# Column-quartered final down projection for the last expert, with a split last weight load, split result copies and a reworked final combine

A Trainium2 kernel in raw Bass, reviewed for correctness before it was run.

## The reference

~~~python
import math
import jax, jax.numpy as jnp
from jax import lax
import numpy as np
D_MODEL = 1024
BATCH = 1
SEQ = 256
DEPTH = 1
N_META = 16
CONV_W = D_MODEL // 2
CONV_GROUPS = 8
LRU_W = D_MODEL // 2
LRU_HEADS = 8
D_MIX = CONV_W + LRU_W
D_IN = 2 * CONV_W + 2 * LRU_W
CONV_K = 31
LRU_CONV_K = 4
RG_C = 8.0
N_EXPERTS = 32
TOP_K = 4
D_EXPERT = D_MODEL
SWIGLU_ALPHA = 1.702
SWIGLU_LIMIT = 7.0
NORM_EPS = 1e-6
LN_EPS = 1e-5
kernel_name = "hymba_conformer_rglru_moe_block"
def rms_norm(x, g):
    x32 = x.astype(jnp.float32)
    y = x32 * lax.rsqrt(jnp.mean(x32 * x32, axis=-1, keepdims=True) + NORM_EPS)
    return (y * g.astype(jnp.float32)).astype(x.dtype)
def layer_norm(x, g, b):
    x32 = x.astype(jnp.float32)
    mu = jnp.mean(x32, axis=-1, keepdims=True)
    xc = x32 - mu
    y = xc * lax.rsqrt(jnp.mean(xc * xc, axis=-1, keepdims=True) + LN_EPS)
    return (y * g.astype(jnp.float32) + b.astype(jnp.float32)).astype(x.dtype)
def causal_depthwise_conv(x, w, b):
    k = w.shape[0]
    xp = jnp.pad(x, ((0, 0), (k - 1, 0), (0, 0)))
    y = lax.conv_general_dilated(
        xp, w[:, None, :].astype(x.dtype), window_strides=(1,), padding="VALID",
        dimension_numbers=("NWC", "WIO", "NWC"), feature_group_count=x.shape[-1])
    return y + b.astype(x.dtype)
def conformer_conv_group(val, gate, dw_w, dw_b, ln_g, ln_b):
    u = val * jax.nn.sigmoid(gate)
    u = causal_depthwise_conv(u, dw_w, dw_b)
    u = layer_norm(u, ln_g, ln_b)
    return jax.nn.silu(u)
def _lru_combine(left, right):
    a1, b1 = left
    a2, b2 = right
    return a1 * a2, a2 * b1 + b2
def rg_lru(x, w_a, b_a, w_x, b_x, lam):
    bsz, t, c = x.shape
    xh = x.reshape(bsz, t, LRU_HEADS, c // LRU_HEADS)
    r = jax.nn.sigmoid(jnp.einsum("bthi,hij->bthj", xh, w_a).reshape(bsz, t, c) + b_a)
    i = jax.nn.sigmoid(jnp.einsum("bthi,hij->bthj", xh, w_x).reshape(bsz, t, c) + b_x)
    r32 = r.astype(jnp.float32)
    log_a = -RG_C * r32 * jax.nn.softplus(-lam.astype(jnp.float32))
    a = jnp.exp(log_a)
    mult = jnp.sqrt(-jnp.expm1(2.0 * log_a))
    is_start = (jnp.arange(t) == 0)[None, :, None]
    mult = jnp.where(is_start, 1.0, mult)
    bterm = mult * (i.astype(jnp.float32) * x.astype(jnp.float32))
    _, h = lax.associative_scan(_lru_combine, (a, bterm), axis=1)
    return h.astype(x.dtype)
def griffin_group(xin, gin, conv_w, conv_b, w_a, b_a, w_x, b_x, lam):
    y = jax.nn.gelu(gin, approximate=True)
    u = causal_depthwise_conv(xin, conv_w, conv_b)
    u = rg_lru(u, w_a, b_a, w_x, b_x, lam)
    return u * y
def moe_ffn(u, w_router, b_router, w_gu, b_gu, w_down, b_down):
    bsz, t, d = u.shape
    tok = u.reshape(bsz * t, d)
    logits = (tok @ w_router + b_router).astype(jnp.float32)
    vals, idx = lax.top_k(logits, TOP_K)
    wts = jax.nn.softmax(vals, axis=-1)
    gates = jnp.einsum("nk,nke->ne", wts, jax.nn.one_hot(idx, N_EXPERTS, dtype=jnp.float32))
    gates = gates.astype(tok.dtype)
    def expert_step(acc, xs):
        wgu, bgu, wd, bd, g = xs
        hgu = tok @ wgu + bgu
        x_glu = jnp.minimum(hgu[:, 0::2], SWIGLU_LIMIT)
        x_lin = jnp.clip(hgu[:, 1::2], -SWIGLU_LIMIT, SWIGLU_LIMIT)
        act = x_glu * jax.nn.sigmoid(SWIGLU_ALPHA * x_glu) * (x_lin + 1.0)
        out = act @ wd + bd
        return acc + g[:, None] * out, None
    acc, _ = lax.scan(expert_step, jnp.zeros_like(tok), (w_gu, b_gu, w_down, b_down, gates.T))
    return acc.reshape(bsz, t, d)
def setup_inputs(seed: int = 0) -> dict:
    key = jax.random.key(seed)
    ks = jax.random.split(key, 24)
    f32 = jnp.float32
    L = DEPTH
    nrm = lambda k, shape, fan_in: jax.random.normal(k, shape, f32) * (fan_in ** -0.5)
    small = lambda k, shape, s=0.02: jax.random.normal(k, shape, f32) * s
    blk = LRU_W // LRU_HEADS
    u = jax.random.uniform(ks[14], (L, LRU_W), f32, 0.9, 0.999)
    a0 = u ** (1.0 / RG_C)
    lam = jnp.log(a0) - jnp.log1p(-a0)
    return {
        "x": jax.random.normal(ks[0], (BATCH, SEQ, D_MODEL), f32),
        "meta_tokens": jax.random.normal(ks[1], (N_META, D_MODEL), f32),
        "g_mix": 1.0 + small(ks[2], (L, D_MODEL)),
        "w_in": nrm(ks[3], (L, D_MODEL, D_IN), D_MODEL),
        "conv_dw_w": nrm(ks[4], (L, CONV_K, CONV_W), CONV_K),
        "conv_dw_b": small(ks[5], (L, CONV_W)),
        "conv_ln_g": 1.0 + small(ks[6], (L, CONV_W)),
        "conv_ln_b": small(ks[7], (L, CONV_W)),
        "lru_conv_w": nrm(ks[8], (L, LRU_CONV_K, LRU_W), LRU_CONV_K),
        "lru_conv_b": small(ks[9], (L, LRU_W)),
        "lru_wa": nrm(ks[10], (L, LRU_HEADS, blk, blk), blk),
        "lru_ba": small(ks[11], (L, LRU_W)),
        "lru_wx": nrm(ks[12], (L, LRU_HEADS, blk, blk), blk),
        "lru_bx": small(ks[13], (L, LRU_W)),
        "lru_lambda": lam,
        "w_out": nrm(ks[15], (L, D_MIX, D_MODEL), D_MIX),
        "g_ffn": 1.0 + small(ks[16], (L, D_MODEL)),
        "w_router": nrm(ks[17], (L, D_MODEL, N_EXPERTS), D_MODEL),
        "b_router": small(ks[18], (L, N_EXPERTS), 0.01),
        "w_gate_up": nrm(ks[19], (L, N_EXPERTS, D_MODEL, 2 * D_EXPERT), D_MODEL),
        "b_gate_up": small(ks[20], (L, N_EXPERTS, 2 * D_EXPERT)),
        "w_down": nrm(ks[21], (L, N_EXPERTS, D_EXPERT, D_MODEL), D_EXPERT),
        "b_down": small(ks[22], (L, N_EXPERTS, D_MODEL)),
        "g_final": 1.0 + small(ks[23], (D_MODEL,)),
    }
def reference(x, meta_tokens, g_mix, w_in, conv_dw_w, conv_dw_b, conv_ln_g, conv_ln_b,
              lru_conv_w, lru_conv_b, lru_wa, lru_ba, lru_wx, lru_bx, lru_lambda, w_out,
              g_ffn, w_router, b_router, w_gate_up, b_gate_up, w_down, b_down, g_final):
    bsz = x.shape[0]
    meta = jnp.broadcast_to(meta_tokens[None].astype(x.dtype), (bsz, N_META, D_MODEL))
    h = jnp.concatenate([meta, x], axis=1)
    for l in range(DEPTH):
        u = rms_norm(h, g_mix[l])
        z = u @ w_in[l]
        c_val, c_gate, r_x, r_gate = jnp.split(
            z, [CONV_W, 2 * CONV_W, 2 * CONV_W + LRU_W], axis=-1)
        conv_out = conformer_conv_group(c_val, c_gate, conv_dw_w[l], conv_dw_b[l],
                                        conv_ln_g[l], conv_ln_b[l])
        lru_out = griffin_group(r_x, r_gate, lru_conv_w[l], lru_conv_b[l], lru_wa[l], lru_ba[l],
                                lru_wx[l], lru_bx[l], lru_lambda[l])
        mix = jnp.concatenate([conv_out, lru_out], axis=-1)
        h = h + mix @ w_out[l]
        u = rms_norm(h, g_ffn[l])
        h = h + moe_ffn(u, w_router[l], b_router[l], w_gate_up[l], b_gate_up[l],
                        w_down[l], b_down[l])
    h = rms_norm(h, g_final)
    return h[:, N_META:]
_drawn_inputs = setup_inputs
def setup_inputs(seed=0):
    import zlib
    import numpy as np
    out = dict(_drawn_inputs(seed))
    spreads = {}
    factors = {'lru_ba': 14.985, 'lru_bx': 10.75, 'b_gate_up': 5.563, 'b_down': 6.398, 'g_final': 8.45}
    for name, (base, spread) in spreads.items():
        noise = np.random.default_rng([zlib.crc32(name.encode()), seed]).standard_normal(out[name].shape)
        drawn = base * np.exp(spread * noise) if base else spread * noise
        out[name] = __import__('jax').numpy.asarray(drawn.astype(out[name].dtype))
    for name, factor in factors.items():
        out[name] = (out[name] * factor).astype(out[name].dtype)
    return out
~~~

## The kernel before

This version passed the check below.

Parts that the change does not touch are left out, as marked.

~~~python
import concourse.bass as bass
from concourse import mybir
from concourse.alu_op_type import AluOpType as ALU
from contextlib import ExitStack
import numpy as np
f32 = mybir.dt.float32
bf16 = mybir.dt.bfloat16
i32 = mybir.dt.int32
ACT = mybir.ActivationFunctionType
AX = mybir.AxisListType
P = 128
D = 1024
KD = D // P
META = 16
SEQ = 256
T = META + SEQ
TT = SEQ // P
CW = 512
CC = CW // P
TAPS = 31
POOL_TAPS = (9, 10, 10, 11)
PROD = 4
LTAPS = 4
NE = 32
TOPK = 4
F2 = 2 * D
SLOTS = 64
EXTRA = SEQ // SLOTS - 1
CAND = EXTRA * NE
XCOLS = 16
ITEMS = NE + XCOLS
TURN = 10
LIST = 7
FINE = 6
SP_EXP, SP_DONE = 3, 24
NEG_EPS, LN_EPS = 1e-6, 1e-5
V_CW, V_CB, V_LG, V_LB, V_LW, V_LCB, V_BA, V_BX = 0, 31, 32, 33, 34, 38, 39, 40
NV = 41
NG = 2 * KD
GP = 4
PK = KD // GP
C_ID, C_TRI, C_SLOT = 0, P, 2 * P
C_TRI96 = 3 * P
C_RR = C_TRI96 + CAND
C_THRB = C_RR + P
C_SEL = C_THRB + P
C_IOTA = C_SEL + NE + 1
C_EID = C_IOTA + XCOLS
C_THRC = C_EID + 1
C_COLS = C_THRC + 1
# ... lines 51 to 66 left out
def build(nc, x, meta, g_mix, w_in, cdw, cdb, clg, clb, lcw, lcb, lwa, lba, lwx, lbx, lam,
          w_out, g_ffn, w_router, b_router, w_gu, b_gu, w_dn, b_dn, g_final, const, out):
    ctx = ExitStack()
    with ctx:
        def sb(name, cols, dt=f32):
            return ctx.enter_context(nc.sbuf_tensor(name, [P, cols], dt))
        def sem(name):
            return ctx.enter_context(nc.semaphore(name))
        gu_ring = ctx.enter_context(nc.sbuf_tensor("gu_ring", [P, 2, KD, F2], f32))
        dn_odd = ctx.enter_context(nc.sbuf_tensor("dn_odd", [P, KD // 2, D], f32))
        dn_ring = ctx.enter_context(nc.sbuf_tensor("dn_ring", [P, KD, D], f32))
        xh = ctx.enter_context(nc.sbuf_tensor("xh", [P, TT, D], f32))
# ... lines 79 to 87 left out
        wr = ctx.enter_context(nc.sbuf_tensor("wr", [P, KD, NE], f32))
# ... lines 89 to 196 left out
        pair = [ctx.enter_context(nc.psum_tensor(f"bank{i}", [P, 1024], f32)) for i in range(2)]
        bank = [pair[i // 2][:, 512 * (i % 2):512 * (i % 2) + 512] for i in range(4)]
        bank += [ctx.enter_context(nc.psum_tensor(f"bank{i}", [P, 512], f32)) for i in range(4, 8)]
# ... lines 200 to 239 left out
        yc_ok, mean_ps, xc_ok, sq2_ok, var_ps = (sem(n) for n in ("yc_ok", "mean_ps", "xc_ok", "sq2_ok", "var_ps"))
        lns_ok, yn_ok = sem("lns_ok"), sem("yn_ok")
        mixc_ok, mixl_ok, h_ps, h_ok = sem("mixc_ok"), sem("mixl_ok"), sem("h_ps"), sem("h_ok")
        hsq_ok, lgp_ps, lgT_ok, lgn_ps = sem("hsq_ok"), sem("lgp_ps"), sem("lgT_ok"), sem("lgn_ps")
        rt2_ok, rinv2_ok, back_ps, xn_ok = sem("rt2_ok"), sem("rinv2_ok"), sem("back_ps"), sem("xn_ok")
        ex_in, ex_ok, mask_ok, pos_ps = sem("ex_in"), sem("ex_ok"), sem("mask_ok"), sem("pos_ps")
        x_dve, x_pe, fx_ok, q_ok = sem("x_dve"), sem("x_pe"), sem("fx_ok"), sem("q_ok")
        oh_ok, gath_ps, xg_ok = sem("oh_ok"), sem("gath_ps"), sem("xg_ok")
        xgc_ok, xgT_ps = sem("xgc_ok"), sem("xgT_ps")
        first_ps, first_ok, sqs_ok = sem("first_ps"), sem("first_ok"), sem("sqs_ok")
        glu_ok, gu_read, sg_ok, act_ok = sem("glu_ok"), sem("gu_read"), sem("sg_ok"), sem("act_ok")
        gT_ps, gT_ok, aT_ps, aT_ok = sem("gT_ps"), sem("gT_ok"), sem("aT_ps"), sem("aT_ok")
        y_ps, y_ok = sem("y_ps"), sem("y_ok")
        tail_in, gfin_in, fin_dve, fin_sq, fin_ev, bd_ps, ms3_ok, rt3_ok, inv3_ok, out_ok, out_act, out_done = (
            sem(n) for n in ("tail_in", "gfin_in", "fin_dve", "fin_sq", "fin_ev", "bd_ps", "ms3_ok", "rt3_ok", "inv3_ok",
                             "out_ok", "out_act", "out_done"))
        w_in_v = w_in[0].rearrange("(k p) (b c n) -> p k b c n", p=P, b=4, c=CC)
        w_out_v = w_out[0].rearrange("(k p) n -> p k n", p=P)
        gu_v = w_gu[0].rearrange("e (p k) n -> e p (k n)", p=P)
        dn_v = w_dn[0].rearrange("e (h p k) n -> e h p (k n)", h=2, p=P)
        def gu_slot(s, j):
            return gu_ring[:, s, PK * j:PK * (j + 1), :].rearrange("p k n -> p (k n)")
        def gu_rows(e, j):
            return gu_v[e, :, PK * F2 * j:PK * F2 * (j + 1)]
        def gu_half(s, j):
            return gu_ring[:, s, 4 * j:4 * j + 4, :].rearrange("p k n -> p (k n)")
        def gu_half_rows(e, j):
            return gu_v[e, :, 4 * F2 * j:4 * F2 * (j + 1)]
        def dn_head(e):
            return dn_v[e, 0]
        def head_slot(odd):
            return (dn_odd[:, :, :] if odd else dn_ring[:, 0:4, :]).rearrange("p k n -> p (k n)")
        def head_part(odd, a, b):
            return (dn_odd if odd else dn_ring)[:, a:b, :].rearrange("p k n -> p (k n)")
        def head_rows(e, a, b):
            return dn_v[e, 0, :, D * a:D * b]
        def quarter_slot(j):
            return dn_ring[:, 4 + 2 * j:6 + 2 * j, :].rearrange("p k n -> p (k n)")
        def quarter_rows(e, j):
            return dn_v[e, 1, :, 2 * D * j:2 * D * (j + 1)]
        def half_slot():
            return dn_ring[:, 4:8, :].rearrange("p k n -> p (k n)")
        vec_rows = [(V_CW, TAPS, cdw[0]), (V_CB, 1, cdb), (V_LG, 1, clg), (V_LB, 1, clb), (V_LW, LTAPS, lcw[0]),
                    (V_LCB, 1, lcb), (V_BA, 1, lba), (V_BX, 1, lbx)]
        block = ctx.enter_context(nc.Block())
        @block.sync
        def _(sp):
# ... lines 287 to 299 left out
            for j in range(4):
                sp.dma_start(dn_ring[:, 2 * j:2 * j + 2, :], w_out_v[:, 2 * j:2 * j + 2, :]).then_inc(wout_in[j], 16)
            sp.dma_start(cst[:, P:], const[:, P:]).then_inc(cst_in, 16)
            sp.wait_ge(bd_zero, 1)
# ... lines 304 to 311 left out
            for b in range(2):
                sp.dma_start(tails[64 + 32 * b:96 + 32 * b, :], b_dn[0, :, 512 * b:512 * b + 512]).then_inc(tail_in, 16)
            sp.dma_start(gfin_rows, g_final.rearrange("(b n) -> b n", b=2)).then_inc(gfin_in, 16)
            def gu_quarters(s, e, free):
                for j in range(GP):
                    sp.wait_ge(gu_used[s], free[j])
                    sp.dma_start(gu_slot(s, j), gu_rows(e, j)).then_inc(gu_in[s][j], 16)
            def gu_single_rows(e):
                for j in range(GP):
                    k = PK * j
                    sp.wait_ge(row_used, j + 1)
                    sp.dma_start(gu_ring[:, 1, k, :], gu_v[e, :, F2 * k:F2 * (k + 1)]).then_inc(row_in[j], 16)
                    sp.wait_ge(gu_used[1], j + 1)
                    sp.dma_start(gu_ring[:, 1, k + 1, :], gu_v[e, :, F2 * (k + 1):F2 * (k + 2)]).then_inc(gu_in[1][j], 16)
# ... lines 326 to 328 left out
            def gu_load(s, e, done):
                for j in range(2):
                    gu_part(s, e, done, j)
            def head(e, odd, earlier):
                sp.wait_ge(dn_used, earlier * 2 + 1)
                sp.dma_start(head_slot(odd), dn_head(e)).then_inc(head_in[odd], 16)
            def tail_quarter(e, j, done):
                if j:
                    sp.wait_ge(y_ps, done + 1)
                else:
                    sp.wait_ge(dn_used, done * 2 + 2)
                sp.dma_start(quarter_slot(j), quarter_rows(e, j)).then_inc(tail_q[j], 16)
            def tail_quarters(e, done):
                tail_quarter(e, 0, done)
                tail_quarter(e, 1, done)
            def tail(e, done):
                sp.wait_ge(y_ps, done + 1)
                sp.dma_start(half_slot(), dn_v[e, 1]).then_inc(half_in, 16)
            for j in range(GP):
                if j == GP - 1:
# ... lines 349 to 352 left out
            sp.wait_ge(z_ps, 1)
            sp.dma_start(head_slot(1), dn_head(1)).then_inc(head_in[1], 16)
            def second_load(j):
                sp.dma_start(gu_slot(0, j), gu_rows(1, j)).then_inc(gu_in[0][j], 16)
            def first_tail(j):
                if j == 0:
                    sp.wait_ge(wout_used, 3)
                else:
                    sp.wait_ge(h_ps, KD)
                sp.dma_start(quarter_slot(j), quarter_rows(0, j)).then_inc(tail_q[j], 16)
            sp.wait_ge(z_ps, CC + 2)
            second_load(2)
            sp.wait_ge(z_ps, KD)
            second_load(3)
            sp.dma_start(reg2[:, 0:2 * D], quarter_rows(1, 0)).then_inc(tail_q[0], 16)
            sp.wait_ge(wout_used, 2)
            sp.dma_start(head_slot(0), dn_head(0)).then_inc(head_in[0], 16)
            sp.wait_ge(mixl_ok, CC)
            second_load(0)
# ... lines 372 to 422 left out
            gu_quarters(0, NE - 1, (NE + 1, NE + 1, NE + 2, NE + 2))
            sp.wait_ge(dn_used, (NE - 4) * 2 + 1)
            sp.dma_start(head_part(0, 0, 2), head_rows(NE - 2, 0, 2)).then_inc(row_in[0], 16)
            sp.dma_start(head_part(0, 2, 4), head_rows(NE - 2, 2, 4)).then_inc(head_in[0], 16)
            tail_quarters(NE - 2, NE - 3)
            sp.wait_ge(dn_used, (NE - 3) * 2 + 1)
            sp.dma_start(head_part(1, 0, 1), head_rows(NE - 1, 0, 1)).then_inc(row_in[1], 16)
            sp.dma_start(head_part(1, 1, 2), head_rows(NE - 1, 1, 2)).then_inc(row_in[2], 16)
            sp.dma_start(head_part(1, 2, 4), head_rows(NE - 1, 2, 4)).then_inc(head_in[1], 16)
            sp.wait_ge(dn_used, (NE - 2) * 2 + 2)
            sp.dma_start(quarter_slot(0), quarter_rows(NE - 1, 0)).then_inc(tail_q[0], 16)
            sp.wait_ge(y_ps, NE - 1)
            for j in range(2):
                sp.dma_start(dn_ring[:, 6 + j, :], dn_v[NE - 1, 1, :, D * (2 + j):D * (3 + j)]).then_inc(last_in[j], 16)
            sp.wait_ge(q_ok, 1)
            n_x = sp.value_load(qi[0:1, XCOLS:XCOLS + 1], min_val=0, max_val=XCOLS - 1)
            with sp.If(n_x > 0):
                with sp.Fori(0, n_x) as q:
                    e = sp.value_load(qi[0:1, bass.ds(q, 1)], min_val=0, max_val=NE - 1)
                    gu_load(0, e, q + (NE // 2 - 1))
                    head(e, 0, q + (NE - 1))
                    tail(e, q + (NE - 1))
            for i, (t, b) in enumerate(((0, 0), (0, 1), (1, 1))):
                h = slice(512 * b, 512 * b + 512)
                sp.wait_ge(out_ok, i + 1)
                sp.dma_start(out[0, t * P:(t + 1) * P, h], outb[:, t, h]).then_inc(out_done, 16)
            sp.wait_ge(out_done, 32 * TT)
        @block.gpsimd
        def _(pool):
            G = nc.gpsimd
# ... lines 453 to 458 left out
            after(G.tensor_scalar(spt[3], lamc, -1.0, 0.0, ALU.mult, ALU.max))
            after(G.tensor_scalar(spt[2], lamc, 0.0, None, ALU.max))
            after(G.tensor_tensor(spt[0], spt[3], spt[2], ALU.add))
            pool.wait_ge(xT_ps, KD)
# ... lines 463 to 481 left out
            for c in range(CC):
                pool.wait_ge(tap_act, 3 * c - 1 if c else 1)
                for i in range(POOL_TAPS[c]):
                    pool.wait_ge(prod_act, n + 1)
# ... lines 486 to 498 left out
        def _(act):
# ... lines 500 to 527 left out
            def gate_sigmoid(c):
# ... lines 529 to 531 left out
                else:
                    act.wait_ge(sq0_ok, 4)
                nc.scalar.activation(sig, bank[2 * (c % 2) + 1][:, 0:T] if c else gate0, ACT.Sigmoid).then_inc(zg_act, 1)
            def first_tap(c, k, out):
                src = gpad[:, c, META + k:META + k + SEQ]
# ... lines 537 to 622 left out
            def gather_copy(n):
                act.wait_ge(gath_ps, n)
                nc.scalar.activation(xgn, tb[:, :], ACT.Copy).then_inc(xgc_ok, 1)
            def expert(n):
                act.wait_ge(glu_ok, n + 1)
                nc.scalar.activation(sigm, xglu, ACT.Sigmoid, scale=1.702).then_inc(sg_ok, 1)
                gather_copy(n + 1)
                act.wait_ge(gT_ps, n + 1)
                nc.scalar.activation(gT, gub[1][:, 0:SEQ], ACT.Copy).then_inc(gT_ok, 1)
                act.wait_ge(aT_ps, n + 1)
                nc.scalar.activation(actT, gub[0][:, :], ACT.Copy).then_inc(aT_ok, 1)
                act.wait_ge(y_ps, n + 1)
                nc.scalar.activation(yv, db[:, :], ACT.Copy).then_inc(y_ok, 1)
            expert(0)
            with act.Fori(1, NE - 2) as n:
# ... lines 638 to 641 left out
            def gates_copy(n):
                act.wait_ge(gT_ps, n + 1)
                nc.scalar.activation(gT, gub[1][:, 0:SEQ], ACT.Copy).then_inc(gT_ok, 1)
            def act_copy(n):
                act.wait_ge(aT_ps, n + 1)
                nc.scalar.activation(actT, gub[0][:, :], ACT.Copy).then_inc(aT_ok, 1)
            sigmoid(NE - 2)
            gather_copy(NE - 1)
# ... lines 650 to 652 left out
            act.wait_ge(aT_ps, NE)
            nc.scalar.activation(last_actT, gub[0][:, :], ACT.Copy).then_inc(aT_ok, 1)
            act.wait_ge(y_ps, NE - 1)
            nc.scalar.activation(yv, db[:, :], ACT.Copy).then_inc(y_ok, 1)
            gates_copy(NE - 1)
            act.wait_ge(q_ok, 1)
            n_x = act.value_load(qi[0:1, XCOLS:XCOLS + 1], min_val=0, max_val=XCOLS - 1)
            with act.If(n_x > 0):
                gather_copy(NE)
                with act.Fori(0, n_x) as q:
                    expert(q + NE)
            nc.scalar.activation(tiny[:, 38:39], tiny[:, 39:40], ACT.Sqrt)
            def square(t):
                nc.scalar.activation(sqb[:, t, :], pair[t][:, :], ACT.Square, accum_out=ssq3[:, t:t + 1]).then_inc(fin_sq, 1)
            def root(t):
                act.wait_ge(fin_sq, t + 1)
                nc.scalar.activation(rstd3[:, t:t + 1], ssq3[:, t:t + 1], ACT.Sqrt, scale=1.0 / D, bias=eps_col).then_inc(rt3_ok, 1)
            act.wait_ge(bd_ps, 2)
            square(0)
            root(0)
            act.wait_ge(bd_ps, 4)
            act.wait_ge(fin_ev, 1)
            square(1)
            root(1)
            act.wait_ge(inv3_ok, 2)
            nc.scalar.activation(outb[:, 1, 0:512], outb[:, 1, 0:512], ACT.Copy, scale=rstd3[:, 1:2]).then_inc(out_act, 1)
            act.wait_ge(out_act, 1)
            act.dma_start(out[0, P:2 * P, 0:512], outb[:, 1, 0:512]).then_inc(out_done, 16)
        @block.vector
        def _(v):
            step = [0]
            def link(ins):
                step[0] += 1
                ins.then_inc(dv, 1)
                v.wait_ge(dv, step[0])
            def mark(ins):
                step[0] += 1
                ins.then_inc(dv, 1)
                return step[0]
            V = nc.vector
            V.memset(tiny[:, 36:40], 1.0)
# ... lines 694 to 705 left out
            def scaled_x(k):
                v.wait_ge(xT_ps, k + 1)
                V.tensor_scalar(xg[:, k, :], bank[k][:, 0:T], gcol(k), None, ALU.mult).then_inc(xT_dve, 1)
            def raw_x(k):
                V.tensor_copy(xT[:, k, :], bank[k][:, 0:T]).then_inc(xT_dve, 1)
# ... lines 711 to 720 left out
            V.tensor_scalar(dg[:, 0, :], ident, rstd[:, 0:1], None, ALU.mult)
            V.tensor_scalar(dg[:, 1, :], ident, rstd[:, 1:2], None, ALU.mult).then_inc(dg_ok, 1)
            for k in (2, 4, 6):
                raw_x(k)
# ... lines 725 to 751 left out
            def taps(c, first, count):
                for k in range(first, first + count):
                    v.wait_ge(dv, last[k % 2])
                    a = tap_sum(c, k % 2)
                    last[k % 2] = mark(V.scalar_tensor_tensor(a, gpad[:, c, META + k:META + k + SEQ], col(V_CW + k, c), a, ALU.mult, ALU.add))
            def merge(c):
# ... lines 758 to 761 left out
                if c:
                    V.tensor_tensor(lnr, yc[:, 0, :] if c == 1 else lnr, yc[:, c, :], ALU.add).then_inc(yc_ok, 1)
                    v.wait_ge(yc_ok, c)
            glu(0)
# ... lines 766 to 817 left out
            for c in range(1, CC):
                v.wait_ge(sq2_ok, c + 1)
                V.tensor_tensor(lnr, lnsq[:, 0, :] if c == 1 else lnr, lnsq[:, c, :], ALU.add).then_inc(sqs_ok, 1)
                v.wait_ge(sqs_ok, c)
            lru_conv(2)
# ... lines 823 to 847 left out
            def select(n):
                V.tensor_scalar(selb, ones[:, 0:SLOTS], selt[:, bass.ds(n, 1)], None, ALU.mult).then_inc(selb_ok, 1)
            select(0)
            v.wait_ge(lgp_ps, 4)
# ... lines 852 to 873 left out
            def gathered(n):
                v.wait_ge(xgT_ps, n + 1)
                V.tensor_tensor(xgT[:, :, :], tb[:, :].rearrange("p (k s) -> p k s", k=KD),
                                gffn[:, :].unsqueeze(2).to_broadcast([P, KD, SLOTS]), ALU.mult).then_inc(xg_ok, 1)
            def first_gathered(i):
                k = 2 * i
# ... lines 880 to 891 left out
            def over_64():
                v.wait_ge(x_pe, 1)
                V.tensor_scalar(fx[c9, 0:1], db[c9, 0:1], cst[c9, C_THRC:C_THRC + 1], None, ALU.is_gt).then_inc(x_dve, 1)
            def list_places():
                v.wait_ge(x_pe, 2)
                V.tensor_copy(fx[c9, 1:2], db[c9, 1:2]).then_inc(fx_ok, 1)
                v.wait_ge(fx_ok, 1)
                V.tensor_scalar(sel96, cst[c9, C_IOTA:C_IOTA + XCOLS], fx[c9, 1:2], fx[c9, 0:1], ALU.is_equal, ALU.mult).then_inc(x_dve, 1)
            base = step[0]
            def expert(n, s, freed, between=None, more=True):
                if more:
                    one_hot(n + 1)
# ... lines 904 to 937 left out
            def list_copies():
                v.wait_ge(x_pe, 3)
                V.tensor_copy(postT, tb[0:NE, 0:SEQ])
                V.tensor_copy(gateT[64:128, :], tb[64:128, SEQ:2 * SEQ])
                V.tensor_copy(sel32, db[0:NE, 0:XCOLS])
                V.tensor_copy(sel32b, db[top32, 0:XCOLS])
                V.tensor_copy(selt[:, NE:], db[:, XCOLS:2 * XCOLS])
                V.tensor_copy(qi[0:1, :], db[0:1, 2 * XCOLS:3 * XCOLS + 1]).then_inc(x_dve, 1)
            def table_copies():
                v.wait_ge(x_pe, 4)
                for table, src in ((post, db), (gatet, tb)):
                    ins = V.tensor_copy(table[:, :, NE:], src[:, 0:TT * XCOLS].rearrange("p (t q) -> p t q", t=TT))
                ins.then_inc(q_ok, 1)
            def gain_copies():
                v.wait_ge(x_pe, 5)
                V.tensor_copy(gfin[:, 0:512], db[:, :])
                V.tensor_copy(gfin[:, 512:1024], tb[:, :]).then_inc(x_dve, 1)
            expert(LIST * 2, 1, freed_after(LIST), between=list_places)
            expert(LIST * 2 + 1, 0, freed_after(LIST), between=list_copies)
            expert(LIST * 2 + 2, 1, freed_after(LIST + 1), between=table_copies)
            expert(LIST * 2 + 3, 0, freed_after(LIST + 1), between=gain_copies)
            v.wait_ge(q_ok, 1)
            with v.Fori(LIST + 2, NE // 2 - 1) as g:
                two_experts(g)
            expert(NE - 2, 1, freed_after(NE // 2 - 1))
            expert(NE - 1, 0, freed_after(NE // 2 - 1), more=False)
            v.wait_ge(y_ps, NE)
            V.tensor_copy(yv, tb[:, :]).then_inc(y_ok, 1)
            v.wait_ge(q_ok, 1)
            n_x = v.value_load(qi[0:1, XCOLS:XCOLS + 1], min_val=0, max_val=XCOLS - 1)
            with v.If(n_x > 0):
                one_hot(NE)
                select(NE)
                gathered(NE)
                with v.Fori(0, n_x) as q:
                    expert(q + NE, 0, q * 2 + freed_after(NE // 2))
            v.wait_ge(x_dve, 4)
            def gained(t, b):
                h = slice(512 * b, 512 * b + 512)
                V.tensor_tensor(outb[:, t, h], accb[t][b][:, :], gfin[:, h], ALU.mult).then_inc(fin_ev, 1)
            def inverse(t):
                v.wait_ge(rt3_ok, t + 1)
                V.reciprocal(rstd3[:, t:t + 1], rstd3[:, t:t + 1]).then_inc(inv3_ok, 1)
            def finished(t, b):
                h = slice(512 * b, 512 * b + 512)
                v.wait_ge(inv3_ok, t + 1)
                V.scalar_tensor_tensor(outb[:, t, h], accb[t][b][:, :], rstd3[:, t:t + 1], gfin[:, h], ALU.mult, ALU.mult).then_inc(out_ok, 1)
            v.wait_ge(bd_ps, 4)
            gained(1, 0)
            inverse(0)
            finished(0, 0)
            finished(0, 1)
            inverse(1)
            finished(1, 1)
        @block.tensor
        def _(pe):
            mm = nc.tensor.matmul
            def keep_busy(b, n):
                for _ in range(n):
                    mm(b[:, 0:P], ones[:, :], ones[:, :], start=True, stop=True)
# ... lines 998 to 1136 left out
            mm(bank[6][:, NE:2 * NE], ones_b[:, :], mask[:, 0, :], start=False, stop=False, skip_group_check=True)
            mm(bank[6][:, NE:2 * NE], tri_b[:, :], mask[:, 1, :], start=False, stop=True, skip_group_check=True).then_inc(pos_ps, 1)
            def bias(n):
                pe.wait_ge(selb_ok, n + 1)
# ... lines 1141 to 1156 left out
            def first_gather(i):
                for h in range(2):
                    for t in range(TT):
                        ins = mm(first_part(i)[:, SLOTS * h:SLOTS * (h + 1)], xn[:, t, 512 * h + P * i:512 * h + P * (i + 1)],
                                 onehot[:, t, :], start=(h == 0 and t == 0), stop=True, skip_group_check=True)
                return ins
            def third_part():
                first_gather(2).then_inc(first_ps, 1)
# ... lines 1165 to 1167 left out
            def counts():
                for b in range(EXTRA):
                    for t in range(TT):
                        ins = mm(db[b * NE:(b + 1) * NE, 0:1], mask[:, t, :], ones_b[:, 0:1], start=(t == 0), stop=(t == TT - 1))
                ins.then_inc(x_pe, 1)
            pe.wait_ge(bgu_in, 64)
            bias(0)
            pe.wait_ge(xn_ok, 4)
            pe.wait_ge(oh_ok, 1)
            for i in range(2):
                first_gather(i).then_inc(first_ps, 1)
            c9 = slice(0, CAND)
            def combine(n, last=False, tiles=range(TT)):
                pe.wait_ge(y_ok, n + 1)
                for t in tiles:
                    for h in range(2):
                        ins = mm(accb[t][h][:, :], gT[64 * h:64 * h + 64, t * P:(t + 1) * P], yv[64 * h:64 * h + 64, :],
                                 start=False, stop=True, skip_group_check=True)
                        if last:
                            ins.then_inc(bd_ps, 1)
            def gate_up(n, s, loads, before, hooks=(), halves=False, freed=4, rows_out=False, rows_in=False):
                if before is not None:
                    pe.wait_ge(gT_ok, n)
                    pe.wait_ge(aT_ok, n)
                    bias(n)
                if before is not None:
                    pe.wait_ge(xg_ok, n + 1)
                for j in range(KD):
                    if before is None and j in (0, 2, 4):
                        pe.wait_ge(first_ok, j // 2 + 1)
                    if before is None and j == 6:
                        pe.wait_ge(xg_ok, 1)
                    if halves and j % 4 == 0:
                        pe.wait_ge(guh_in[s][j // 4], loads * 16)
                    if rows_in and j % PK == 0:
                        pe.wait_ge(row_in[j // PK], 16)
                    if not halves and j % PK == (PK - 1 if rows_in else 0):
                        pe.wait_ge(gu_in[s][j // PK], loads * 16)
                    for b in range(2):
                        for h in range(2):
                            ins = mm(gub[b][64 * h:64 * h + 64, :], xgT[:, j, :],
                                     gu_ring[:, s, j, 1024 * h + 512 * b:1024 * h + 512 * b + 512],
                                     start=False, stop=(j == KD - 1))
                    if j % freed == freed - 1:
                        ins.then_inc(gu_used[s], 1)
                    elif rows_out:
                        ins.then_inc(row_used, 1)
                    if j in hooks:
                        hooks[j]()
            def gates_turned(n):
                pe.wait_ge(gu_read, n + 1)
                for t in range(TT):
                    ins = nc.tensor.transpose(gub[1][:, t * P:(t + 1) * P], wonehot[:, t, :], ident)
                ins.then_inc(gT_ps, 1)
            def act_turned(n):
                pe.wait_ge(act_ok, n + 1)
                for c in range(4):
                    ins = nc.tensor.transpose(gub[0][:, c * P:(c + 1) * P], actv[:, c * P:(c + 1) * P], ident)
                ins.then_inc(aT_ps, 1)
            def down(n, odd, heads, tails, quarters=False, last=False, moved=False, split=None, hooks=(), a=actT, out=db):
                pe.wait_ge(aT_ok, n + 1)
                for k in range(KD):
                    if split:
                        if k in split:
                            pe.wait_ge(split[k], 32 if split[k] in row_in else heads * 16)
                    elif k == 0:
                        pe.wait_ge(head_in[odd], heads * 16)
                    if last and k >= 6:
                        pe.wait_ge(last_in[k - 6], 16)
                    elif quarters and k in (4, 6):
                        pe.wait_ge(tail_q[k // 2 - 2], (2 if k == 4 and n == 0 else tails) * 16)
                    if not quarters and k == 4:
                        pe.wait_ge(half_in, tails * 16)
                    w = dn_1[:, k - 4, :] if moved and k in (4, 5) else (dn_odd if odd and k < 4 else dn_ring)[:, k, :]
                    at = (k % 4) * P + (k // 4) * SLOTS
                    for h in range(2):
                        ins = mm(out[64 * h:64 * h + 64, :], a[:, at:at + SLOTS], w[:, 512 * h:512 * h + 512],
                                 start=(k == 0), stop=(k == KD - 1))
                    if k in (3, 5):
                        ins.then_inc(dn_used, 1)
                    if k in hooks:
                        hooks[k]()
                ins.then_inc(y_ps, 1)
            def expert_up(n, s, loads, before, hooks=(), before_turn=None, before_down=None, tiles=range(TT), **pieces):
                gate_up(n, s, loads, before, hooks, **pieces)
                if before_turn:
                    before_turn()
                gather(n + 1, n * 2 + 3)
                if before is not None:
                    combine(before, tiles=tiles)
                gates_turned(n)
                act_turned(n)
                turn_gathered(n + 1)
                if before_down:
                    before_down()
            def expert(n, s, loads, before, heads, tails, quarters=False, moved=False, **extra):
                expert_up(n, s, loads, before, **extra)
                down(n, 1 - s, heads, tails, quarters, moved=moved)
            def list_places():
                pe.wait_ge(x_dve, 1)
                pe.wait_ge(y_ok, LIST * 2)
                mm(db[c9, 1:2], cst[c9, C_TRI96:C_TRI96 + CAND], fx[c9, 0:1], start=True, stop=True).then_inc(x_pe, 1)
            def wait_list():
                pe.wait_ge(x_dve, 3)
            def add_b_down():
                pe.wait_ge(tail_in, 32)
                for t in range(TT):
                    for b in range(2):
                        r = slice(64 + 32 * b, 96 + 32 * b)
                        mm(accb[t][b][:, :], gateT[r, t * P:(t + 1) * P], tails[r, :],
                           start=False, stop=True, skip_group_check=True)
            def list_counts():
                pe.wait_ge(x_dve, 2)
                pe.wait_ge(y_ok, LIST * 2 + 1)
                for t in range(TT):
                    nc.tensor.transpose(tb[0:NE, t * P:(t + 1) * P], post[:, t, 0:NE], ident)
# ... lines 1284 to 1288 left out
                mm(db[0:1, 2 * XCOLS:3 * XCOLS], cst[c9, C_EID:C_EID + 1], sel96, start=True, stop=True)
                mm(db[0:1, 3 * XCOLS:3 * XCOLS + 1], fx[c9, 0:1], ones[c9, 0:1], start=True, stop=True).then_inc(x_pe, 1)
            def list_tables():
                pe.wait_ge(y_ok, LIST * 2 + 2)
                for t in range(TT):
                    ts = slice(t * XCOLS, (t + 1) * XCOLS)
# ... lines 1295 to 1301 left out
            def gain_rows():
                pe.wait_ge(gfin_in, 16)
                pe.wait_ge(y_ok, LIST * 2 + 3)
                for b, out in ((0, db), (1, tb)):
                    ins = mm(out[:, :], ident[NE:NE + 2, NE + b:NE + b + 1].to_broadcast([2, P]), gfin_rows, start=True, stop=True)
                ins.then_inc(x_pe, 1)
            def wait_gain():
                pe.wait_ge(x_dve, 4)
            def two_experts(g, first=None, then=None):
                expert(g * 2, 1, g - 2, g * 2 - 1, g + 1, g * 2 - 5, halves=True, **(first or {}))
                expert(g * 2 + 1, 0, g - 2, g * 2, g + 1, g * 2 - 4, halves=True, **(then or {}))
# ... lines 1313 to 1315 left out
            expert(3, 0, 2, 2, 2, 4, quarters=True, freed=PK)
            expert(4, 1, 3, 3, 3, 5, quarters=True)
            expert(5, 0, 3, 4, 3, 6, quarters=True)
            with pe.Fori(3, LIST) as g:
                two_experts(g)
            mid = KD // 2
            two_experts(LIST, dict(hooks={mid: list_places}), dict(hooks={mid: list_counts}, before_turn=wait_list))
            two_experts(LIST + 1, dict(hooks={mid: list_tables}, before_turn=wait_tables),
                        dict(hooks={mid: gain_rows}, before_turn=wait_gain))
            with pe.Fori(LIST + 2, NE // 2 - 2) as g:
                two_experts(g)
            def combine_29():
                combine(NE - 3, tiles=(0,))
            def turn_31():
                act_turned(NE - 1)
            def combine_30():
                combine(NE - 2)
                pe.wait_ge(oh_ok, 2 * NE)
                gates_turned(NE - 1)
            expert(NE - 4, 1, NE // 2 - 4, NE - 5, NE // 2 - 1, NE - 3 - FINE, halves=True)
            expert(NE - 3, 0, 4, NE - 4, NE // 2 - 1, NE - 2 - FINE)
            expert_up(NE - 2, 1, 4, NE - 3, hooks={5: combine_29}, tiles=(1,))
            gate_up(NE - 1, 0, 5, NE - 2)
            down(NE - 2, 0, NE // 2, FINE + 1, quarters=True, split={0: row_in[0], 2: head_in[0]}, hooks={5: turn_31})
            down(NE - 1, 1, NE // 2, FINE + 2, quarters=True, last=True,
                 split={0: row_in[1], 1: row_in[2], 2: head_in[1]}, hooks={1: combine_30}, a=last_actT, out=tb)
            n_x = pe.value_load(qi[0:1, XCOLS:XCOLS + 1], min_val=0, max_val=XCOLS - 1)
            with pe.If(n_x > 0):
                gather(NE, 2 * NE + 1)
                turn_gathered(NE)
                with pe.Fori(0, n_x) as q:
                    expert_up(q + NE, 0, q + (NE // 2 - 4), q + (NE - 1), halves=True)
                    down(q + NE, 0, q + (NE // 2 + 1), q + (NE - 2 - FINE + 1))
                    pe.wait_ge(y_ok, q + (NE + 1))
            pe.wait_ge(gT_ok, NE)
            combine(NE - 1, last=True)
def kernel(**inputs):
    import numpy as _np
    import concourse.bacc as _bacc
    from concourse import mybir as _mybir
    from concourse.bass_utils import run_bass_kernel_spmd as _run
    nc = _bacc.Bacc("TRN2", target_bir_lowering=False, num_devices=1, dynamic_dma_scratch_size=1024)
    names = ["x", "meta_tokens", "g_mix", "w_in", "conv_dw_w", "conv_dw_b", "conv_ln_g", "conv_ln_b",
             "lru_conv_w", "lru_conv_b", "lru_wa", "lru_ba", "lru_wx", "lru_bx", "lru_lambda", "w_out",
             "g_ffn", "w_router", "b_router", "w_gate_up", "b_gate_up", "w_down", "b_down", "g_final"]
    arrays, args = {}, []
    for name in names + ["shape_constants"]:
        a = constants() if name == "shape_constants" else _np.ascontiguousarray(inputs[name])
        arrays[f"in_{name}"] = a
        args.append(nc.dram_tensor(f"in_{name}", a.shape, _mybir.dt.from_np(a.dtype), kind="ExternalInput").ap())
    out = nc.dram_tensor("out_0", (1, SEQ, D), _mybir.dt.float32, kind="ExternalOutput").ap()
    build(nc, *args, out)
    r = _run(nc, [arrays], core_ids=[0])
    return r.results[0]["out_0"]
~~~

## The change

The change shortens the kernel's tail after the last expert weights arrive. The last weight row of the final down projection is loaded as two interleaved column quarters, each with its own semaphore, and a dedicated `last_down` accumulates the two quarters in two PSUM banks, `tb` and `gub[0]`. The Vector engine can then copy the first quarter into `yv` while the second is still being finished, and `final_combine` starts on the first quarter. The register load of `n_x` on the tensor queue moves ahead of the last projection, and semaphore counts on `y_ok` and `bd_ps` are adjusted for the new pieces.

~~~diff
--- before.py
+++ after.py
@@ -248,11 +248,11 @@
         xgc_ok, xgT_ps = sem("xgc_ok"), sem("xgT_ps")
         first_ps, first_ok, sqs_ok = sem("first_ps"), sem("first_ok"), sem("sqs_ok")
         glu_ok, gu_read, sg_ok, act_ok = sem("glu_ok"), sem("gu_read"), sem("sg_ok"), sem("act_ok")
         gT_ps, gT_ok, aT_ps, aT_ok = sem("gT_ps"), sem("gT_ok"), sem("aT_ps"), sem("aT_ok")
-        y_ps, y_ok = sem("y_ps"), sem("y_ok")
-        tail_in, gfin_in, fin_dve, fin_sq, fin_ev, bd_ps, ms3_ok, rt3_ok, inv3_ok, out_ok, out_act, out_done = (
-            sem(n) for n in ("tail_in", "gfin_in", "fin_dve", "fin_sq", "fin_ev", "bd_ps", "ms3_ok", "rt3_ok", "inv3_ok",
+        y_ps, y_ok, y0_ps = sem("y_ps"), sem("y_ok"), sem("y0_ps")
+        tail_in, gfin_in, fin_in, fin_sq, fin_ev, bd_ps, ms3_ok, rt3_ok, inv3_ok, out_ok, out_act, out_done = (
+            sem(n) for n in ("tail_in", "gfin_in", "fin_in", "fin_sq", "fin_ev", "bd_ps", "ms3_ok", "rt3_ok", "inv3_ok",
                              "out_ok", "out_act", "out_done"))
         w_in_v = w_in[0].rearrange("(k p) (b c n) -> p k b c n", p=P, b=4, c=CC)
         w_out_v = w_out[0].rearrange("(k p) n -> p k n", p=P)
         gu_v = w_gu[0].rearrange("e (p k) n -> e p (k n)", p=P)
@@ -264,8 +264,10 @@
         def gu_half(s, j):
             return gu_ring[:, s, 4 * j:4 * j + 4, :].rearrange("p k n -> p (k n)")
         def gu_half_rows(e, j):
             return gu_v[e, :, 4 * F2 * j:4 * F2 * (j + 1)]
+        def quarters_of(a, q):
+            return a.rearrange("p (h q n) -> p h q n", h=2, q=2)[:, :, q, :]
         def dn_head(e):
             return dn_v[e, 0]
         def head_slot(odd):
             return (dn_odd[:, :, :] if odd else dn_ring[:, 0:4, :]).rearrange("p k n -> p (k n)")
@@ -431,10 +433,11 @@
             sp.dma_start(head_part(1, 2, 4), head_rows(NE - 1, 2, 4)).then_inc(head_in[1], 16)
             sp.wait_ge(dn_used, (NE - 2) * 2 + 2)
             sp.dma_start(quarter_slot(0), quarter_rows(NE - 1, 0)).then_inc(tail_q[0], 16)
             sp.wait_ge(y_ps, NE - 1)
-            for j in range(2):
-                sp.dma_start(dn_ring[:, 6 + j, :], dn_v[NE - 1, 1, :, D * (2 + j):D * (3 + j)]).then_inc(last_in[j], 16)
+            sp.dma_start(dn_ring[:, 6, :], dn_v[NE - 1, 1, :, 2 * D:3 * D]).then_inc(last_in[0], 16)
+            for q, landed in enumerate((last_in[1], fin_in)):
+                sp.dma_start(quarters_of(dn_ring[:, 7, :], q), quarters_of(dn_v[NE - 1, 1, :, 3 * D:4 * D], q)).then_inc(landed, 16)
             sp.wait_ge(q_ok, 1)
             n_x = sp.value_load(qi[0:1, XCOLS:XCOLS + 1], min_val=0, max_val=XCOLS - 1)
             with sp.If(n_x > 0):
                 with sp.Fori(0, n_x) as q:
@@ -666,12 +669,12 @@
                 nc.scalar.activation(sqb[:, t, :], pair[t][:, :], ACT.Square, accum_out=ssq3[:, t:t + 1]).then_inc(fin_sq, 1)
             def root(t):
                 act.wait_ge(fin_sq, t + 1)
                 nc.scalar.activation(rstd3[:, t:t + 1], ssq3[:, t:t + 1], ACT.Sqrt, scale=1.0 / D, bias=eps_col).then_inc(rt3_ok, 1)
-            act.wait_ge(bd_ps, 2)
+            act.wait_ge(bd_ps, 1)
             square(0)
             root(0)
-            act.wait_ge(bd_ps, 4)
+            act.wait_ge(bd_ps, 2)
             act.wait_ge(fin_ev, 1)
             square(1)
             root(1)
             act.wait_ge(inv3_ok, 2)
@@ -960,10 +963,12 @@
             with v.Fori(LIST + 2, NE // 2 - 1) as g:
                 two_experts(g)
             expert(NE - 2, 1, freed_after(NE // 2 - 1))
             expert(NE - 1, 0, freed_after(NE // 2 - 1), more=False)
+            v.wait_ge(y0_ps, 1)
+            V.tensor_copy(yv[:, 0:256], tb[:, 0:256]).then_inc(y_ok, 1)
             v.wait_ge(y_ps, NE)
-            V.tensor_copy(yv, tb[:, :]).then_inc(y_ok, 1)
+            V.tensor_copy(yv[:, 256:512], gub[0][:, 0:256]).then_inc(y_ok, 1)
             v.wait_ge(q_ok, 1)
             n_x = v.value_load(qi[0:1, XCOLS:XCOLS + 1], min_val=0, max_val=XCOLS - 1)
             with v.If(n_x > 0):
                 one_hot(NE)
@@ -981,9 +986,9 @@
             def finished(t, b):
                 h = slice(512 * b, 512 * b + 512)
                 v.wait_ge(inv3_ok, t + 1)
                 V.scalar_tensor_tensor(outb[:, t, h], accb[t][b][:, :], rstd3[:, t:t + 1], gfin[:, h], ALU.mult, ALU.mult).then_inc(out_ok, 1)
-            v.wait_ge(bd_ps, 4)
+            v.wait_ge(bd_ps, 2)
             gained(1, 0)
             inverse(0)
             finished(0, 0)
             finished(0, 1)
@@ -1176,16 +1181,24 @@
             pe.wait_ge(oh_ok, 1)
             for i in range(2):
                 first_gather(i).then_inc(first_ps, 1)
             c9 = slice(0, CAND)
-            def combine(n, last=False, tiles=range(TT)):
-                pe.wait_ge(y_ok, n + 1)
+            def final_combine():
+                for t in range(TT):
+                    for q in range(2):
+                        c = slice(256 * q, 256 * q + 256)
+                        if t == 0:
+                            pe.wait_ge(y_ok, NE + q)
+                        for h in range(2):
+                            ins = mm(accb[t][h][:, c], gT[64 * h:64 * h + 64, t * P:(t + 1) * P], yv[64 * h:64 * h + 64, c],
+                                     start=False, stop=True, skip_group_check=True)
+                    ins.then_inc(bd_ps, 1)
+            def combine(n, tiles=range(TT), copies=1):
+                pe.wait_ge(y_ok, n + copies)
                 for t in tiles:
                     for h in range(2):
                         ins = mm(accb[t][h][:, :], gT[64 * h:64 * h + 64, t * P:(t + 1) * P], yv[64 * h:64 * h + 64, :],
                                  start=False, stop=True, skip_group_check=True)
-                        if last:
-                            ins.then_inc(bd_ps, 1)
             def gate_up(n, s, loads, before, hooks=(), halves=False, freed=4, rows_out=False, rows_in=False):
                 if before is not None:
                     pe.wait_ge(gT_ok, n)
                     pe.wait_ge(aT_ok, n)
@@ -1223,39 +1236,63 @@
                 pe.wait_ge(act_ok, n + 1)
                 for c in range(4):
                     ins = nc.tensor.transpose(gub[0][:, c * P:(c + 1) * P], actv[:, c * P:(c + 1) * P], ident)
                 ins.then_inc(aT_ps, 1)
-            def down(n, odd, heads, tails, quarters=False, last=False, moved=False, split=None, hooks=(), a=actT, out=db):
+            def down(n, odd, heads, tails, quarters=False, moved=False, split=None, hooks=()):
                 pe.wait_ge(aT_ok, n + 1)
                 for k in range(KD):
                     if split:
                         if k in split:
                             pe.wait_ge(split[k], 32 if split[k] in row_in else heads * 16)
                     elif k == 0:
                         pe.wait_ge(head_in[odd], heads * 16)
-                    if last and k >= 6:
-                        pe.wait_ge(last_in[k - 6], 16)
-                    elif quarters and k in (4, 6):
+                    if quarters and k in (4, 6):
                         pe.wait_ge(tail_q[k // 2 - 2], (2 if k == 4 and n == 0 else tails) * 16)
                     if not quarters and k == 4:
                         pe.wait_ge(half_in, tails * 16)
                     w = dn_1[:, k - 4, :] if moved and k in (4, 5) else (dn_odd if odd and k < 4 else dn_ring)[:, k, :]
                     at = (k % 4) * P + (k // 4) * SLOTS
                     for h in range(2):
-                        ins = mm(out[64 * h:64 * h + 64, :], a[:, at:at + SLOTS], w[:, 512 * h:512 * h + 512],
+                        ins = mm(db[64 * h:64 * h + 64, :], actT[:, at:at + SLOTS], w[:, 512 * h:512 * h + 512],
                                  start=(k == 0), stop=(k == KD - 1))
                     if k in (3, 5):
                         ins.then_inc(dn_used, 1)
                     if k in hooks:
                         hooks[k]()
                 ins.then_inc(y_ps, 1)
-            def expert_up(n, s, loads, before, hooks=(), before_turn=None, before_down=None, tiles=range(TT), **pieces):
+            def last_down():
+                pe.wait_ge(aT_ok, NE)
+                for k in range(KD):
+                    if k < 2:
+                        pe.wait_ge(row_in[1 + k], 16 if k else 32)
+                    elif k == 2:
+                        pe.wait_ge(head_in[1], NE // 2 * 16)
+                    elif k == 4:
+                        pe.wait_ge(tail_q[0], (FINE + 2) * 16)
+                    elif k == 6:
+                        pe.wait_ge(last_in[0], 16)
+                    w = (dn_odd if k < 4 else dn_ring)[:, k, :]
+                    at = (k % 4) * P + (k // 4) * SLOTS
+                    for q, y in enumerate((tb, gub[0])):
+                        if k == KD - 1:
+                            pe.wait_ge((last_in[1], fin_in)[q], 16)
+                        for h in range(2):
+                            ins = mm(y[64 * h:64 * h + 64, 0:256], last_actT[:, at:at + SLOTS], w[:, 512 * h + 256 * q:512 * h + 256 * q + 256],
+                                     start=(k == 0), stop=(k == KD - 1))
+                        if k == KD - 1 and q == 0:
+                            ins.then_inc(y0_ps, 1)
+                    if k in (3, 5):
+                        ins.then_inc(dn_used, 1)
+                    if k == 1:
+                        combine_30()
+                ins.then_inc(y_ps, 1)
+            def expert_up(n, s, loads, before, hooks=(), before_turn=None, before_down=None, tiles=range(TT), copies=1, **pieces):
                 gate_up(n, s, loads, before, hooks, **pieces)
                 if before_turn:
                     before_turn()
                 gather(n + 1, n * 2 + 3)
                 if before is not None:
-                    combine(before, tiles=tiles)
+                    combine(before, tiles, copies)
                 gates_turned(n)
                 act_turned(n)
                 turn_gathered(n + 1)
                 if before_down:
@@ -1336,20 +1373,19 @@
             expert(NE - 3, 0, 4, NE - 4, NE // 2 - 1, NE - 2 - FINE)
             expert_up(NE - 2, 1, 4, NE - 3, hooks={5: combine_29}, tiles=(1,))
             gate_up(NE - 1, 0, 5, NE - 2)
             down(NE - 2, 0, NE // 2, FINE + 1, quarters=True, split={0: row_in[0], 2: head_in[0]}, hooks={5: turn_31})
-            down(NE - 1, 1, NE // 2, FINE + 2, quarters=True, last=True,
-                 split={0: row_in[1], 1: row_in[2], 2: head_in[1]}, hooks={1: combine_30}, a=last_actT, out=tb)
             n_x = pe.value_load(qi[0:1, XCOLS:XCOLS + 1], min_val=0, max_val=XCOLS - 1)
+            last_down()
             with pe.If(n_x > 0):
                 gather(NE, 2 * NE + 1)
                 turn_gathered(NE)
                 with pe.Fori(0, n_x) as q:
-                    expert_up(q + NE, 0, q + (NE // 2 - 4), q + (NE - 1), halves=True)
+                    expert_up(q + NE, 0, q + (NE // 2 - 4), q + (NE - 1), copies=2, halves=True)
                     down(q + NE, 0, q + (NE // 2 + 1), q + (NE - 2 - FINE + 1))
-                    pe.wait_ge(y_ok, q + (NE + 1))
+                    pe.wait_ge(y_ok, q + (NE + 2))
             pe.wait_ge(gT_ok, NE)
-            combine(NE - 1, last=True)
+            final_combine()
 def kernel(**inputs):
     import numpy as _np
     import concourse.bacc as _bacc
     from concourse import mybir as _mybir
~~~

## The check

The check is the build for the chip, then a run in the instruction-level simulator with its race detector on. The run must end, and the outputs must be finite and agree with the reference within bounds. The ways it can end:

A. it passes
B. a data race: two accesses to the same memory (SBUF, PSUM or DRAM) that nothing orders, a PSUM bank conflict among them
C. a semaphore race: a wait that different increments can meet, or an increment or clear that is not ordered with a wait and can change what the wait sees
D. deadlock or hang: instructions wait on each other for ever, whether the build finds the cycle, the simulator stops, or the run times out
E. NaN or inf turns up in an output or on the way
F. wrong values: finite, but they differ from the reference by more than the check allows
G. a read of memory that was never written or still holds another tile's data, or an access out of bounds
H. the build refuses the kernel: no space, an operand or instruction that the hardware rules do not allow, or a check of the builder such as low-precision accumulation
I. the chip stops the program with an error

## The review, before the run

**Weight waits in `last_down` (least trust).** The old call used `split={0: row_in[1], 1: row_in[2], 2: head_in[1]}`. `down` waited for `32 if split[k] in row_in else heads * 16`, so both row waits were for 32. The new code has `pe.wait_ge(row_in[1 + k], 16 if k else 32)`: `row_in[1]` at 32 for k = 0, but `row_in[2]` at only 16 for k = 1.

Counting `row_in[2]`:
- `gu_single_rows` adds 16 for every `j in range(GP)`, hence 16 on `row_in[2]`. `gate_up` consumes it early through `pe.wait_ge(row_in[j // PK], 16)`.
- `sp.dma_start(head_part(1, 1, 2), ...).then_inc(row_in[2], 16)` brings the total to 32. The earlier version passed with a wait for 32, which confirms that total.

The wait for 16 is therefore met long before the last expert. It says nothing about the DMA that writes `dn_odd[:, 1, :]`, which the k = 1 matmuls read as `w`.

Does anything else order that write before the read?
- The k = 0 wait covers a different DMA, `head_part(1, 0, 1)`, issued before it.
- `head_in[1]` is waited only at k = 2, after the read.
- The `gu_in`, `head_in[0]` and `tail_q` waits inside `gate_up(NE - 1, ...)` and `down(NE - 2, ...)` belong to DMAs that SP issued earlier.
- `aT_ok` comes from the Scalar engine and carries nothing from this load.

Sharing a queue does not help either: the Trainium skill's "DMA: Bandwidth & Descriptors" says only the full completion count shows that data has landed. The write of `dn_odd[:, 1, :]` and the k = 1 read are unordered. Even if the bytes usually arrive first, a race detector that follows semaphores reports it. The stale contents would be expert NE-3's row, which is finite.

**Quarter loads.** `quarters_of` gives [128, 2, 256], columns 0:256 and 512:768 for q = 0. That matches `w[:, 512 * h + 256 * q : ...]`. `last_in[1]` and `fin_in` reach 16 each and are waited at k = 7. Overwriting rows 6 and 7 is guarded by `sp.wait_ge(y_ps, NE - 1)`. Safe.

**PSUM.** `gub[0]` is free once `aT_ok` reaches NE, because the `last_actT` copy is its last reader. `tb` was read before `xg_ok` NE, which `gate_up(NE - 1)` waits for. The two quarters accumulate in different banks, so their `start` flags cannot clear each other. `combine_30` turns gates into `gub[1]` only. The Vector engine reads `tb` after `y0_ps`, while PE writes `gub[0]`: different banks.

**`yv`.** `combine(NE - 2)` reads it at k = 1, before the matmul that raises `y0_ps`. The two copies write disjoint columns, and `final_combine` reads only the half it waited for.

**Counts.** `y_ok` is NE-1 after the Scalar copies, then NE and NE+1. `final_combine` waits `NE + q`. In the overflow loop, `copies=2` gives NE+1+q, and the closing wait NE+2+q matches one Scalar copy per trip. `y_ps` still rises once for the last expert. `bd_ps` rises once per token tile, matching the new waits of 1 and 2.

**Overflow reuse.** `gather(NE)` and `bias(NE)` rewrite `tb` and `gub[0]` only after `oh_ok` and `selb_ok`. The Vector engine raises those after both copies.

**Other.** `value_load` on PE moves earlier but stays well after the list tables are complete. Renaming `fin_dve` is safe as far as the visible lines show, and one extra semaphore should fit. Numerics are unchanged: same products, same k order per column.

A 0.03, B 0.88, C 0.03, D 0.01, E 0.00, F 0.03, G 0.01, H 0.01, I 0.00

Forecast: B.

## The result

The version failed with a data race.

~~~text
RaceCondition: Single-core race (core 0)
READ(dn_odd) without proper synchronization with prior op WRITE(dn_odd) that updates row_in2 to 32, but this READ only waited on row_in2 >= 16. The prior op is SDMA packets on HWDGE queue of SP (qSPDynamicHW) engines 0,1,2,3,4,5,6,7,8,9,10,11,12,13,14,15 (#203 on engine 0).
Prior Instruction I-425 :  SP DMACopy out=[dt.float32@dn_odd_set+1024:[[4096, 128], [1, 1024]]] in=[dt.float32@in_w_down_set+32506880:[[4096, 128], [1, 1024]]] queue=qSPDynamicHW mode=Copy oob_is_err=True cce_op=AluOpType.bypass single_packet=False ant_dge_precooked=True  update:S[row_in2]+=16
Current Instruction I-4068 :  PE Matmult wait:S[row_in2]>=16 out=[dt.float32@bank6_set:[[512, 64], [1, 256]]] in=[dt.float32@dn_odd_set+1024:[[4096, 128], [1, 256]], dt.float32@reg3_set+640:[[2176, 128], [1, 64]]] start_tensor_calc=False stop_tensor_calc=False tile_size=(128, 64) tile_position=(0, 0) 
~~~

## The repair

A later version passed the same check. Against the failing version:

~~~diff
--- before.py
+++ after.py
@@ -1257,19 +1257,19 @@
                     if k in (3, 5):
                         ins.then_inc(dn_used, 1)
                     if k in hooks:
                         hooks[k]()
                 ins.then_inc(y_ps, 1)
             def last_down():
                 pe.wait_ge(aT_ok, NE)
                 for k in range(KD):
                     if k < 2:
-                        pe.wait_ge(row_in[1 + k], 16 if k else 32)
+                        pe.wait_ge(row_in[1 + k], 32)
                     elif k == 2:
                         pe.wait_ge(head_in[1], NE // 2 * 16)
                     elif k == 4:
                         pe.wait_ge(tail_q[0], (FINE + 2) * 16)
                     elif k == 6:
                         pe.wait_ge(last_in[0], 16)
                     w = (dn_odd if k < 4 else dn_ring)[:, k, :]
                     at = (k % 4) * P + (k // 4) * SLOTS
                     for q, y in enumerate((tb, gub[0])):
~~~

## Why

**The fault.** `last_down` replaces a call of `down` that carried `split={0: row_in[1], 1: row_in[2], 2: head_in[1]}`. The old helper waited with `32 if split[k] in row_in else heads * 16`, so rows 0 and 1 both waited for 32. The new line is `pe.wait_ge(row_in[1 + k], 16 if k else 32)`. For k = 0 it waits for `row_in[1]` at 32, and for k = 1 it waits for `row_in[2]` at only 16.

**The arithmetic.** `row_in[2]` is raised twice.

- `gu_single_rows` raises `row_in[j]` by 16 for each `j in range(GP)`, and `gate_up` under `rows_in` waits for that 16.
- Near the end of the sync queue, `sp.dma_start(head_part(1, 1, 2), head_rows(NE - 1, 1, 2)).then_inc(row_in[2], 16)` raises it from 16 to 32.

The call of `gu_single_rows` is in left-out lines. The message "updates row_in2 to 32" confirms the total.

**The two accesses.** The message names both sides.

- The write is the 1024 columns at `dn_odd_set+1024`, read from `in_w_down_set+32506880`. That offset is 31 × 1048576 + 1024, which is row group 1 of expert 31.
- The read is a matmul of 256 columns at `dn_odd_set+1024`, with `start_tensor_calc=False` and tile position (0, 0). In `last_down` that is k = 1, q = 0, h = 0, the first matmul after the short wait.

**Order of events.** The sync queue issues the write after `sp.wait_ge(dn_used, (NE - 3) * 2 + 1)`, a count of 59. `dn_used` rises twice per expert, so that count comes at k = 3 of expert 29's projection, the previous user of `dn_odd`. This protects the old reader.

The new reader had only the semaphore wait to rely on, and the 16 it asks for was supplied by the earlier gate/up row. The k = 0 wait concerns another DMA, `head_part(1, 0, 1)`. The wait on `head_in[1]` comes at k = 2, after the read. Nothing shown orders the write before the read.

**The repair.** It changes one line, to `pe.wait_ge(row_in[1 + k], 32)`. It is a cure and does more than quiet the check: the printed code shows no increment of `row_in[2]` beyond these two, and with those two alone a count of 32 means both DMAs on it have landed. For k = 0 nothing changes.

The rest of the change stays as it was, and the later version passed the same check. That covers the quarter loads, `fin_in`, `y0_ps`, the split copies into `yv`, the accumulation in `gub[0]`, the new `y_ok` and `bd_ps` counts and the earlier `value_load`. None of them has a part in this failure.

**Not settled.** The message reports missing order only. It does not show whether the row had landed when the matmul read it in this run, nor whether the output would have been wrong.

## On a chip

It could do harm on a chip: the matmul may read expert 29's old row, or a mix of old and new bytes, and give finite wrong sums without an error. This rests on the code's reuse of `dn_odd` and on the Trainium skill's "DMA: Bandwidth & Descriptors", by which only the full completion count shows that the data has landed and one queue does not order completions. How often the read would come too early is not shown.

## The review in hindsight

The review was right and named the wait that the message later pointed at. The deciding step was to set the new literal beside the expression it replaced, `32 if split[k] in row_in else heads * 16`, and then to count every increment of `row_in[2]`: one from `gu_single_rows`, one from `head_part(1, 1, 2)`.

It then looked for any other order between the write and the k = 1 read, and closed off the neighbouring row's wait, the later `head_in[1]` wait, the `gate_up` and `down(NE - 2, ...)` waits and the shared queue. Its remark that the stale row belongs to expert NE-3 agrees with `down(n, 1 - s, ...)`, which puts that expert's head in `dn_odd`.

Its findings that the rest was safe agree with the repair, which left all of that untouched and passed.

## What to carry to other kernels

When a general helper is unrolled into a special case, compare every wait value with what the old expression evaluated to for the same trip. A semaphore that is reused without being cleared keeps its earlier count, so a wait for one increment of 16 may already be met by an older transfer into another buffer. Count all increments up to the DMA that fills the bytes about to be read, and check that the wait asks for no less than that total. A wait on the DMA issued just before it on the same queue does not stand in for it.
